# Two-deep score banks for the windowed pairs of phase 2, with moved filler matmuls and an early Exp on ScalarE

A Trainium2 kernel in raw Bass, reviewed for correctness before it was run.

## The reference

~~~python
import jax
import jax.numpy as jnp
from jax import lax
import numpy as np
D_MODEL = 1024
BATCH = 1
SEQ = 128
DEPTH = 2
DEC_BATCH = 1
DEC_SEQ = 512
PAST_LEN = 128
GRID_W = 64
HEAD_DIM = 64
MLA_HEADS = 8
MLA_Q_LORA = 256
MLA_KV_LORA = 128
MLA_NOPE = 64
MLA_ROPE = 32
MLA_V = 64
SWA_HEADS = 4
SWA_KV_HEADS = 2
SWA_GROUP = SWA_HEADS // SWA_KV_HEADS
SWA_WINDOW = 128
SWA_BLOCK = 128
NA_HEADS = 4
NA_KH_MAX = 8
NA_KW = 16
N_GROUPS = 4
EXPERTS_PER_GROUP = 4
N_EXPERTS = N_GROUPS * EXPERTS_PER_GROUP
EXPERT_FF = 256
TOP_K = 2
N_MOD = 6
Q_BLOCK = 128
ROPE_THETA = 10000.0
EPS = 1e-6
MASK_VALUE = -1e30
MLA_SCALE = (MLA_NOPE + MLA_ROPE) ** -0.5
HEAD_SCALE = HEAD_DIM ** -0.5
MIX_WIDTH = MLA_HEADS * MLA_V + SWA_HEADS * HEAD_DIM + NA_HEADS * HEAD_DIM
IN_SWA = (SWA_HEADS + 2 * SWA_KV_HEADS) * HEAD_DIM
IN_NA = 3 * NA_HEADS * HEAD_DIM
D_IN = MLA_Q_LORA + MLA_KV_LORA + MLA_ROPE + IN_SWA + IN_NA
kernel_name = 'hybrid_dit_mla_swa_na_hmoe_step'
def rmsnorm(x, g):
    xf = x.astype(jnp.float32)
    y = xf * lax.rsqrt(jnp.mean(xf * xf, axis=-1, keepdims=True) + EPS)
    return (y * g.astype(jnp.float32)).astype(x.dtype)
def rope_1d(x, pos):
    half = x.shape[-1] // 2
    inv_freq = ROPE_THETA ** (-jnp.arange(half, dtype=jnp.float32) / half)
    ang = pos[:, None] * inv_freq[None, :]
    shape = (1, pos.shape[0]) + (1,) * (x.ndim - 3) + (half,)
    cos = jnp.cos(ang).reshape(shape).astype(x.dtype)
    sin = jnp.sin(ang).reshape(shape).astype(x.dtype)
    x1, x2 = x[..., :half], x[..., half:]
    return jnp.concatenate([x1 * cos - x2 * sin, x1 * sin + x2 * cos], axis=-1)
def axial_rope(x):
    t = x.shape[1]
    pos = jnp.arange(t)
    row = (pos // GRID_W).astype(jnp.float32)
    col = (pos % GRID_W).astype(jnp.float32)
    d2 = x.shape[-1] // 2
    return jnp.concatenate([rope_1d(x[..., :d2], row), rope_1d(x[..., d2:], col)], axis=-1)
def modulate(cvec, w_mod_l, b_mod_l):
    m = jnp.einsum('bd,de->be', jax.nn.silu(cvec), w_mod_l) + b_mod_l
    return jnp.split(m[:, None, :], N_MOD, axis=-1)
def mixer_projections(h, w_in_l, g_qa_l, w_uq_l, g_kva_l):
    b, t, _ = h.shape
    p = jnp.einsum('btd,de->bte', h, w_in_l)
    s1 = MLA_Q_LORA
    s2 = s1 + MLA_KV_LORA
    s3 = s2 + MLA_ROPE
    s4 = s3 + IN_SWA
    cq, ckv, kpe, swa, na = jnp.split(p, [s1, s2, s3, s4], axis=-1)
    q_mla = jnp.einsum('btr,re->bte', rmsnorm(cq, g_qa_l), w_uq_l).reshape(b, t, MLA_HEADS, MLA_NOPE + MLA_ROPE)
    ckv = rmsnorm(ckv, g_kva_l)
    q_swa, k_swa, v_swa = jnp.split(swa, [SWA_HEADS * HEAD_DIM, (SWA_HEADS + SWA_KV_HEADS) * HEAD_DIM], axis=-1)
    q_swa = q_swa.reshape(b, t, SWA_HEADS, HEAD_DIM)
    k_swa = k_swa.reshape(b, t, SWA_KV_HEADS, HEAD_DIM)
    v_swa = v_swa.reshape(b, t, SWA_KV_HEADS, HEAD_DIM)
    q_na, k_na, v_na = jnp.split(na, 3, axis=-1)
    q_na = q_na.reshape(b, t, NA_HEADS, HEAD_DIM)
    k_na = k_na.reshape(b, t, NA_HEADS, HEAD_DIM)
    v_na = v_na.reshape(b, t, NA_HEADS, HEAD_DIM)
    return q_mla, ckv, kpe, q_swa, k_swa, v_swa, q_na, k_na, v_na
def mla_expand(ckv, kpe, w_ukv_l):
    b, t, _ = ckv.shape
    kv = jnp.einsum('btc,ce->bte', ckv, w_ukv_l).reshape(b, t, MLA_HEADS, MLA_NOPE + MLA_V)
    k_nope, v = kv[..., :MLA_NOPE], kv[..., MLA_NOPE:]
    k = jnp.concatenate([k_nope, jnp.broadcast_to(kpe[:, :, None, :], (b, t, MLA_HEADS, MLA_ROPE))], axis=-1)
    return k, v
def dense_attention(q, k, v, scale, sink=None):
    b, tq, kh, g, d = q.shape
    nb = tq // Q_BLOCK
    qb = jnp.moveaxis(q.reshape(b, nb, Q_BLOCK, kh, g, d), 1, 0)
    def one_block(q_blk):
        s = jnp.einsum('bqkgd,bskd->bkgqs', q_blk, k).astype(jnp.float32) * scale
        if sink is not None:
            sk = jnp.broadcast_to(sink.astype(jnp.float32)[None, :, :, None, None], s.shape[:-1] + (1,))
            p = jax.nn.softmax(jnp.concatenate([s, sk], axis=-1), axis=-1)[..., :-1]
        else:
            p = jax.nn.softmax(s, axis=-1)
        return jnp.einsum('bkgqs,bskv->bqkgv', p.astype(v.dtype), v)
    o = lax.map(one_block, qb)
    return jnp.moveaxis(o, 0, 1).reshape(b, tq, kh * g * v.shape[-1])
def window_attention(q, k, v, k_ctx, v_ctx, sink, scale):
    b, t, kh, g, d = q.shape
    nb = t // SWA_BLOCK
    qb = q.reshape(b, nb, SWA_BLOCK, kh, g, d)
    def neighbours(a):
        pad = jnp.pad(a, ((0, 0), (SWA_BLOCK, SWA_BLOCK), (0, 0), (0, 0)))
        blk = pad.reshape(b, nb + 2, SWA_BLOCK, kh, a.shape[-1])
        return jnp.concatenate([blk[:, :-2], blk[:, 1:-1], blk[:, 2:]], axis=2)
    kb, vb = neighbours(k), neighbours(v)
    qi = jnp.arange(SWA_BLOCK)
    kj = jnp.arange(3 * SWA_BLOCK)
    rel = kj[None, :] - SWA_BLOCK - qi[:, None]
    kpos = jnp.arange(nb)[:, None, None] * SWA_BLOCK - SWA_BLOCK + kj[None, None, :]
    mask = (jnp.abs(rel)[None] <= SWA_WINDOW) & (kpos >= 0) & (kpos < t)
    s_loc = jnp.einsum('bnqkgd,bnskd->bnkgqs', qb, kb).astype(jnp.float32) * scale
    s_loc = jnp.where(mask[None, :, None, None], s_loc, MASK_VALUE)
    s_ctx = jnp.einsum('bnqkgd,bpkd->bnkgqp', qb, k_ctx).astype(jnp.float32) * scale
    sk = jnp.broadcast_to(sink.astype(jnp.float32)[None, None, :, :, None, None], s_loc.shape[:-1] + (1,))
    p = jax.nn.softmax(jnp.concatenate([s_loc, s_ctx, sk], axis=-1), axis=-1)
    n_loc = 3 * SWA_BLOCK
    n_ctx = k_ctx.shape[1]
    p_loc = p[..., :n_loc].astype(v.dtype)
    p_ctx = p[..., n_loc:n_loc + n_ctx].astype(v.dtype)
    o = jnp.einsum('bnkgqs,bnskv->bnqkgv', p_loc, vb) + jnp.einsum('bnkgqp,bpkv->bnqkgv', p_ctx, v_ctx)
    return o.reshape(b, t, kh * g * v.shape[-1])
def neighbourhood_attention(q, k, v, k_ctx, v_ctx, rpb, scale):
    b, t, h, d = q.shape
    rows = t // GRID_W
    kh = min(NA_KH_MAX, rows)
    r = jnp.arange(rows)
    cidx = jnp.arange(GRID_W)
    row_start = jnp.clip(r - kh // 2, 0, rows - kh)
    key_rows = row_start[:, None] + jnp.arange(kh)[None, :]
    col_start = jnp.clip(cidx - NA_KW // 2, 0, GRID_W - NA_KW)
    col_ok = (cidx[None, :] >= col_start[:, None]) & (cidx[None, :] < col_start[:, None] + NA_KW)
    off_r = key_rows - r[:, None] + NA_KH_MAX - 1
    off_c = jnp.clip(cidx[None, :] - cidx[:, None], -(NA_KW - 1), NA_KW - 1) + NA_KW - 1
    bias = rpb[:, off_r[:, None, :, None], off_c[None, :, None, :]].astype(jnp.float32)
    bias = jnp.where(col_ok[None, None, :, None, :], bias, MASK_VALUE)
    bias = bias.transpose(1, 0, 2, 3, 4).reshape(rows, h, GRID_W, kh * GRID_W)
    qg = q.reshape(b, rows, GRID_W, h, d)
    kg = k.reshape(b, rows, GRID_W, h, d)[:, key_rows].reshape(b, rows, kh * GRID_W, h, d)
    vg = v.reshape(b, rows, GRID_W, h, v.shape[-1])[:, key_rows].reshape(b, rows, kh * GRID_W, h, v.shape[-1])
    s_loc = jnp.einsum('brqhd,brshd->brhqs', qg, kg).astype(jnp.float32) * scale + bias[None]
    s_ctx = jnp.einsum('brqhd,bphd->brhqp', qg, k_ctx).astype(jnp.float32) * scale
    p = jax.nn.softmax(jnp.concatenate([s_loc, s_ctx], axis=-1), axis=-1)
    n_loc = kh * GRID_W
    o = (jnp.einsum('brhqs,brshv->brqhv', p[..., :n_loc].astype(v.dtype), vg)
         + jnp.einsum('brhqp,bphv->brqhv', p[..., n_loc:].astype(v.dtype), v_ctx))
    return o.reshape(b, t, h * v.shape[-1])
def hier_moe(h, w_rg_l, w_re_l, w_gate_l, w_up_l, w_down_l):
    b, t, _ = h.shape
    grp_logits = jnp.einsum('btd,dg->btg', h, w_rg_l).astype(jnp.float32)
    grp_prob = jax.nn.softmax(grp_logits, axis=-1)
    grp_idx = jnp.argmax(grp_logits, axis=-1)
    grp_gate = jnp.max(grp_prob, axis=-1, keepdims=True)
    exp_logits = jnp.einsum('btd,de->bte', h, w_re_l).astype(jnp.float32).reshape(b, t, N_GROUPS, EXPERTS_PER_GROUP)
    grp_onehot = jax.nn.one_hot(grp_idx, N_GROUPS, dtype=jnp.float32)
    exp_logits = jnp.sum(exp_logits * grp_onehot[..., None], axis=2)
    top_val, top_idx = lax.top_k(exp_logits, TOP_K)
    top_w = jax.nn.softmax(top_val, axis=-1) * grp_gate
    expert_id = grp_idx[..., None] * EXPERTS_PER_GROUP + top_idx
    gates = jnp.sum(jax.nn.one_hot(expert_id, N_EXPERTS, dtype=jnp.float32) * top_w[..., None], axis=-2)
    hidden = jax.nn.silu(jnp.einsum('btd,edf->btef', h, w_gate_l)) * jnp.einsum('btd,edf->btef', h, w_up_l)
    hidden = hidden * gates[..., None].astype(hidden.dtype)
    return jnp.einsum('btef,efd->btd', hidden, w_down_l)
def residual_tail(x, heads_out, g1, sh2, sc2, g2, norm2_l, w_out_l, w_rg_l, w_re_l, w_gate_l, w_up_l, w_down_l):
    x = x + g1 * jnp.einsum('bte,ed->btd', heads_out, w_out_l)
    h2 = rmsnorm(x, norm2_l) * (1 + sc2) + sh2
    return x + g2 * hier_moe(h2, w_rg_l, w_re_l, w_gate_l, w_up_l, w_down_l)
def context_layer(x, c_ctx, w_mod_l, b_mod_l, norm1_l, norm2_l, w_in_l, g_qa_l, w_uq_l, g_kva_l, w_ukv_l,
                  sink_l, w_out_l, w_rg_l, w_re_l, w_gate_l, w_up_l, w_down_l):
    b, t, _ = x.shape
    sh1, sc1, g1, sh2, sc2, g2 = modulate(c_ctx[None, :], w_mod_l, b_mod_l)
    h = rmsnorm(x, norm1_l) * (1 + sc1) + sh1
    q_mla, ckv, kpe, q_swa, k_swa, v_swa, q_na, k_na, v_na = mixer_projections(h, w_in_l, g_qa_l, w_uq_l, g_kva_l)
    k_mla, v_mla = mla_expand(ckv, kpe, w_ukv_l)
    o_mla = dense_attention(q_mla[:, :, :, None, :], k_mla, v_mla, MLA_SCALE)
    o_swa = dense_attention(q_swa.reshape(b, t, SWA_KV_HEADS, SWA_GROUP, HEAD_DIM), k_swa, v_swa, HEAD_SCALE,
                            sink_l.reshape(SWA_KV_HEADS, SWA_GROUP))
    o_na = dense_attention(q_na[:, :, :, None, :], k_na, v_na, HEAD_SCALE)
    heads_out = jnp.concatenate([o_mla, o_swa, o_na], axis=-1)
    x = residual_tail(x, heads_out, g1, sh2, sc2, g2, norm2_l, w_out_l, w_rg_l, w_re_l, w_gate_l, w_up_l, w_down_l)
    return x, ckv, kpe, k_swa, v_swa, k_na, v_na
def latent_layer(x, c, ckv_c, kpe_c, kswa_c, vswa_c, kna_c, vna_c, rpb_l,
                 w_mod_l, b_mod_l, norm1_l, norm2_l, w_in_l, g_qa_l, w_uq_l, g_kva_l, w_ukv_l,
                 sink_l, w_out_l, w_rg_l, w_re_l, w_gate_l, w_up_l, w_down_l):
    b, t, _ = x.shape
    sh1, sc1, g1, sh2, sc2, g2 = modulate(c, w_mod_l, b_mod_l)
    h = rmsnorm(x, norm1_l) * (1 + sc1) + sh1
    q_mla, ckv, kpe, q_swa, k_swa, v_swa, q_na, k_na, v_na = mixer_projections(h, w_in_l, g_qa_l, w_uq_l, g_kva_l)
    q_mla = jnp.concatenate([q_mla[..., :MLA_NOPE], axial_rope(q_mla[..., MLA_NOPE:])], axis=-1)
    kpe = axial_rope(kpe[:, :, None, :])[:, :, 0, :]
    k_lat, v_lat = mla_expand(ckv, kpe, w_ukv_l)
    k_ctx, v_ctx = mla_expand(ckv_c, kpe_c, w_ukv_l)
    o_mla = dense_attention(q_mla[:, :, :, None, :], jnp.concatenate([k_lat, k_ctx], axis=1),
                            jnp.concatenate([v_lat, v_ctx], axis=1), MLA_SCALE)
    q_swa = axial_rope(q_swa).reshape(b, t, SWA_KV_HEADS, SWA_GROUP, HEAD_DIM)
    k_swa = axial_rope(k_swa)
    o_swa = window_attention(q_swa, k_swa, v_swa, kswa_c, vswa_c, sink_l.reshape(SWA_KV_HEADS, SWA_GROUP), HEAD_SCALE)
    o_na = neighbourhood_attention(q_na, k_na, v_na, kna_c, vna_c, rpb_l, HEAD_SCALE)
    heads_out = jnp.concatenate([o_mla, o_swa, o_na], axis=-1)
    return residual_tail(x, heads_out, g1, sh2, sc2, g2, norm2_l, w_out_l, w_rg_l, w_re_l, w_gate_l, w_up_l, w_down_l)
def setup_inputs(seed: int = 0) -> dict:
    key = jax.random.key(seed)
    ks = jax.random.split(key, 28)
    def nrm(k, shape, scale=1.0):
        return jax.random.normal(k, shape, jnp.float32) * scale
    return {
        'x_prompt': nrm(ks[0], (BATCH, SEQ, D_MODEL)),
        'x_sample': nrm(ks[1], (DEC_BATCH, DEC_SEQ, D_MODEL)),
        'cache_mla_ckv': nrm(ks[2], (DEC_BATCH, DEPTH, PAST_LEN, MLA_KV_LORA)),
        'cache_mla_kpe': nrm(ks[3], (DEC_BATCH, DEPTH, PAST_LEN, MLA_ROPE)),
        'cache_swa_k': nrm(ks[4], (DEC_BATCH, DEPTH, PAST_LEN, SWA_KV_HEADS, HEAD_DIM)),
        'cache_swa_v': nrm(ks[5], (DEC_BATCH, DEPTH, PAST_LEN, SWA_KV_HEADS, HEAD_DIM)),
        'cache_na_k': nrm(ks[6], (DEC_BATCH, DEPTH, PAST_LEN, NA_HEADS, HEAD_DIM)),
        'cache_na_v': nrm(ks[7], (DEC_BATCH, DEPTH, PAST_LEN, NA_HEADS, HEAD_DIM)),
        'c': nrm(ks[8], (DEC_BATCH, D_MODEL)),
        'c_ctx': nrm(ks[9], (D_MODEL,)),
        'w_mod': nrm(ks[10], (DEPTH, D_MODEL, N_MOD * D_MODEL), 0.5 * D_MODEL ** -0.5),
        'b_mod': nrm(ks[11], (DEPTH, N_MOD * D_MODEL), 0.02),
        'norm1': 1.0 + nrm(ks[12], (DEPTH, D_MODEL), 0.02),
        'norm2': 1.0 + nrm(ks[13], (DEPTH, D_MODEL), 0.02),
        'w_in': nrm(ks[14], (DEPTH, D_MODEL, D_IN), D_MODEL ** -0.5),
        'g_qa': 1.0 + nrm(ks[15], (DEPTH, MLA_Q_LORA), 0.02),
        'w_uq': nrm(ks[16], (DEPTH, MLA_Q_LORA, MLA_HEADS * (MLA_NOPE + MLA_ROPE)), MLA_Q_LORA ** -0.5),
        'g_kva': 1.0 + nrm(ks[17], (DEPTH, MLA_KV_LORA), 0.02),
        'w_ukv': nrm(ks[18], (DEPTH, MLA_KV_LORA, MLA_HEADS * (MLA_NOPE + MLA_V)), MLA_KV_LORA ** -0.5),
        'swa_sink': nrm(ks[19], (DEPTH, SWA_HEADS)),
        'na_rpb': nrm(ks[20], (DEPTH, NA_HEADS, 2 * NA_KH_MAX - 1, 2 * NA_KW - 1), 0.1),
        'w_out': nrm(ks[21], (DEPTH, MIX_WIDTH, D_MODEL), MIX_WIDTH ** -0.5),
        'w_router_grp': nrm(ks[22], (DEPTH, D_MODEL, N_GROUPS), D_MODEL ** -0.5),
        'w_router_exp': nrm(ks[23], (DEPTH, D_MODEL, N_EXPERTS), D_MODEL ** -0.5),
        'w_gate': nrm(ks[24], (DEPTH, N_EXPERTS, D_MODEL, EXPERT_FF), D_MODEL ** -0.5),
        'w_up': nrm(ks[25], (DEPTH, N_EXPERTS, D_MODEL, EXPERT_FF), D_MODEL ** -0.5),
        'w_down': nrm(ks[26], (DEPTH, N_EXPERTS, EXPERT_FF, D_MODEL), EXPERT_FF ** -0.5),
        'norm_final': 1.0 + nrm(ks[27], (D_MODEL,), 0.02),
    }
def reference(x_prompt, x_sample, cache_mla_ckv, cache_mla_kpe, cache_swa_k, cache_swa_v, cache_na_k, cache_na_v,
              c, c_ctx, w_mod, b_mod, norm1, norm2, w_in, g_qa, w_uq, g_kva, w_ukv, swa_sink, na_rpb, w_out,
              w_router_grp, w_router_exp, w_gate, w_up, w_down, norm_final):
    xp, xs = x_prompt, x_sample
    new_ckv, new_kpe, new_ks, new_vs, new_kn, new_vn = [], [], [], [], [], []
    for l in range(DEPTH):
        shared = (w_mod[l], b_mod[l], norm1[l], norm2[l], w_in[l], g_qa[l], w_uq[l], g_kva[l], w_ukv[l],
                  swa_sink[l], w_out[l], w_router_grp[l], w_router_exp[l], w_gate[l], w_up[l], w_down[l])
        xp, ckv, kpe, ks_, vs_, kn_, vn_ = context_layer(xp, c_ctx, *shared)
        new_ckv.append(ckv)
        new_kpe.append(kpe)
        new_ks.append(ks_)
        new_vs.append(vs_)
        new_kn.append(kn_)
        new_vn.append(vn_)
        xs = latent_layer(xs, c, cache_mla_ckv[:, l], cache_mla_kpe[:, l], cache_swa_k[:, l], cache_swa_v[:, l],
                          cache_na_k[:, l], cache_na_v[:, l], na_rpb[l], *shared)
    y_prompt = rmsnorm(xp, norm_final)
    y_sample = rmsnorm(xs, norm_final)
    return (y_prompt, y_sample, jnp.stack(new_ckv, axis=1), jnp.stack(new_kpe, axis=1), jnp.stack(new_ks, axis=1),
            jnp.stack(new_vs, axis=1), jnp.stack(new_kn, axis=1), jnp.stack(new_vn, axis=1))
_drawn_inputs = setup_inputs
def setup_inputs(seed=0):
    import zlib
    import numpy as np
    out = dict(_drawn_inputs(seed))
    spreads = {}
    factors = {'cache_mla_ckv': 5.09,
     'cache_mla_kpe': 7.331,
     'cache_swa_k': 4.556,
     'cache_swa_v': 3.866,
     'cache_na_k': 3.364,
     'cache_na_v': 2.788,
     'norm1': 2.991,
     'norm2': 3.988,
     'g_qa': 8.0,
     'g_kva': 3.027,
     'swa_sink': 64.0,
     'na_rpb': 8.0,
     'norm_final': 9.396}
    for name, (base, spread) in spreads.items():
        noise = np.random.default_rng([zlib.crc32(name.encode()), seed]).standard_normal(out[name].shape)
        drawn = base * np.exp(spread * noise) if base else spread * noise
        out[name] = jnp.asarray(drawn.astype(out[name].dtype))
    for name, factor in factors.items():
        out[name] = (out[name] * factor).astype(out[name].dtype)
    return out
~~~

## The kernel before

This version passed the check below.

Parts that the change does not touch are left out, as marked.

~~~python
from contextlib import ExitStack
import numpy as np
import concourse.bass as bass
from concourse import mybir
F32 = mybir.dt.float32
BF16 = mybir.dt.bfloat16
I32 = mybir.dt.int32
U32 = mybir.dt.uint32
ALU = mybir.AluOpType
ACT = mybir.ActivationFunctionType
AX = mybir.AxisListType
P = 128
D = 1024
KD = D // P
DEPTH = 2
SEQ = 128
DEC = 512
TILES = 5
KVT = 6
TOK = TILES * P
KEYS = KVT * P
GRID_W = 64
EPS = 1e-6
NE = 16
FF = 256
MLA_H, NOPE, ROPE, MV = 8, 64, 32, 64
QK = NOPE + ROPE
NOVF = 9
CAP = P
ROOM = TOK
SLOTS = NE * ROOM
RW = 24
MLA_SCALE = float(QK) ** -0.5
HEAD_SCALE = 0.125
NEG = -3.0e38
PROJ = [4 * i + 8 for i in range(TILES)]
DEEP = 4
LAST = TILES - 1
OUT = 0
TURN0 = [2, 2, 2, 2, 1]
TURN1 = [3, 3, 3, 3, 2]
ROUTE = [4, 4, 4, 4, 3]
POS = [6, 6, 6, None, 4]
PLACE = [6, 6, 6, 5, None]
FAR = 65536.0
LATE = [[2, 2], [2, 2, 2, 1, 1]]
LATE_LIST = [[(i, e) for i, n in enumerate(late) for e in range(2 - n, 2)] for late in LATE]
LATE_BANK = [[0, 2], [0, 4, 6, 2, 0]]
WHOLE = [[], [2, 4]]
ORDER = [4, 0, 1, 2, 3]
AT = [ORDER.index(t) for t in range(TILES)]
MOD_AT = (3, 10, 17)
CHUNKS = [(0, 416), (416, 384), (800, 512), (1312, 384)]
C_CQ, C_CKV, C_KPE, C_QS, C_KS, C_QN, C_KN = 0, 256, 384, 416, 672, 800, 1056
PW = 1312
RPB_ROW = 64
# ... lines 57 to 85 left out
def program(nc, t_in, t_out):
    with ExitStack() as ctx:
        def sb(name, shape, dt=F32):
            return ctx.enter_context(nc.sbuf_tensor(name, shape, dt))
        def sem(name):
            return ctx.enter_context(nc.semaphore(name))
        xbuf = nc.dram_tensor("x_rows", (TOK, D), F32).ap()
        mods = nc.dram_tensor("mods", (2, 6 * D), F32).ap()
        slots = nc.dram_tensor("slots", (SLOTS, D), F32).ap()
# ... lines 95 to 129 left out
        ARENA = 21184
# ... lines 131 to 163 left out
        BIAS = ARENA - 4 * 960
        bias, o = place(BIAS, 4, 960)
        pb2, o = place3(A1, DEEP, 2, 648)
        pt2a, o = place(o, 3, 640)
        pt2 = [[big[:, 0:640], pt2a[:, 0]], [pt2a[:, 1], pt2a[:, 2]]]
# ... lines 169 to 173 left out
        rq, o = place(o, 2, 256)
        pb4 = ring[:, 0:5120].rearrange("p (a b n) -> p a b n", a=DEEP, b=2)
        pt4a, o = place(A3, 4, 640)
        pt4 = [[pt4a[:, 0], pt4a[:, 1]], [pt4a[:, 2], pt4a[:, 3]]]
# ... lines 178 to 198 left out
        WEIGHTS = ARENA - 2048 - 6144
# ... lines 200 to 246 left out
        soon_y = [[[big[:, 0:D], mrow[:, 0:2, :].rearrange("p a b -> p (a b)")], [dn2[:, 0:D], dn2[:, D:2 * D]]],
                  [[ring[:, (2 * i + j) * D:(2 * i + j + 1) * D] for j in range(2)] for i in range(TILES)]]
        stat = {n: sb("st_" + n, [P, 8]) for n in ("mx", "m2", "nm", "sm", "es", "ri")}
        ps = ctx.enter_context(nc.psum_tensor("ps", [P, 8, 512], F32))
        def two(b, n=1024):
            return ps[:, b:b + 2, :].rearrange("p a b -> p (a b)")[:, 0:n]
        S = [Lane(sem(f"s{i}_full"), sem(f"s{i}_free")) for i in range(2)]
        T = Lane(sem("t_full"), sem("t_free"))
        O = Lane(sem("o_full"), sem("o_free"))
        M = Lane(sem("m_full"), sem("m_free"))
# ... lines 257 to 274 left out
        rpb_in, bias_done, sink_set = sem("rpb_in"), sem("bias_done"), sem("sink_set")
        nmax_done, q_done = sem("nmax_done"), sem("q_done")
        res_done, xs_out = sem("res_done"), sem("xs_out")
        rx1, rx1_done, rx2, rx2_done = (sem(n) for n in ("rx1", "rx1_done", "rx2", "rx2_done"))
# ... lines 279 to 321 left out
        def pair_list(phase):
            out = []
            if phase == 2:
                for c in range(2):
                    for t in range(4):
                        lo, hi = max(t - 1, 0), min(t + 1, 3)
                        m0 = {0: 1, 1: 0, 2: 0, 3: 4}[t] * P
                        n = hi - lo + 2
                        out.append(dict(kind="swa", heads=(c, c + 2), t=t, c=c, chunk=4 + c, n=n,
                                        k=[(0, lo * P, (hi + 1) * P), ((n - 1) * P, 4 * P, 5 * P)],
                                        mask=[cst["swa"][:, m0:m0 + n * P]] * 2, v=[*range(lo, hi + 1), 4]))
                for c in range(2):
                    for t in range(4):
                        j0 = (7 - 2 * t) * 64
                        out.append(dict(kind="na", heads=(2 * c, 2 * c + 1), t=t, c=c, chunk=6 + c, n=5,
                                        k=[(0, 0, 512), (512, 512, 640)],
                                        mask=[bias[:, 2 * c + h, j0:j0 + 512] for h in range(2)], v=[*range(5)]))
                for c in range(2):
                    out.append(dict(kind="swa", heads=(c, c + 2), t=4, c=c, chunk=4 + c, n=1, k=[(0, 640, 768)],
                                    mask=[cst["swa"][:, P:2 * P]] * 2, v=[5]))
                for c in range(2):
                    out.append(dict(kind="ctx", heads=(2 * c, 2 * c + 1), t=4, c=c, chunk=6 + c, n=1, k=[(0, 640, 768)],
                                    mask=[cst["swa"][:, P:2 * P]] * 2, v=[5]))
            else:
                for t in ORDER:
                    for c in range(4):
                        keys = [(0, 640, 768)] if t == 4 else [(0, 0, 512), (512, 512, 640)]
                        out.append(dict(kind="mla", heads=(2 * c, 2 * c + 1), t=t, c=c, chunk=c, n=1 if t == 4 else 5,
                                        k=keys, v=[5] if t == 4 else [*range(5)]))
            return out
        PAIRS = {2: pair_list(2), 4: pair_list(4)}
        SINKS = sum(2 * (pr["kind"] == "swa") for pr in PAIRS[2])
        PBASE = {2: 0, 4: 2 * len(PAIRS[2])}
        PPL = 2 * (len(PAIRS[2]) + len(PAIRS[4]))
        STEPS = {2: len(PAIRS[2]) + 4, 4: PROJ[-1] + POS[LAST] + 2}
        pb = {2: pb2, 4: pb4}
        pt = {2: pt2, 4: pt4}
        def queries(pr, h):
            if pr["kind"] == "mla":
                return qT[0:QK, pr["heads"][h], pr["t"] * P:(pr["t"] + 1) * P]
            q = qs if pr["kind"] == "swa" else qn
            return q[64 * h:64 * h + 64, pr["c"], pr["t"] * P:(pr["t"] + 1) * P]
        def keys(pr, h, lo, hi):
            if pr["kind"] == "mla":
                return kT[0:QK, pr["heads"][h], lo:hi]
            if pr["kind"] == "swa":
                return ksT[64 * h:64 * h + 64, lo:hi]
            return knT[64 * h:64 * h + 64, pr["c"], lo:hi]
        def value_rows(pr, h, j):
            if pr["kind"] == "mla":
                return v_mla[:, j, pr["heads"][h] * 64:pr["heads"][h] * 64 + 64]
            at = 64 * h if pr["kind"] == "swa" else 128 + 64 * pr["heads"][h]
            return v_loc[:, j, at:at + 64]
        def column(p, h):
            return slice(2 * (p % 4) + h, 2 * (p % 4) + h + 1)
        def split(phase, n):
            return (n, 0) if n == 1 or phase == 2 else (3, n - 3)
        block = ctx.enter_context(nc.Block())
        @block.tensor
        def _(pe):
            def transpose(out, in_):
                return pe.transpose(out, in_, ident)
            def spin(b, n):
                for _ in range(n):
                    pe.matmul(ps[:, b, 0:256], zeros[:, 0:P], zeros[:, :], start=True, stop=True)
            def mod_group(L, g, ks=range(KD)):
                first = (L, g) == (0, 0)
                if ks[0] == 0:
                    M.take(pe, ("mod", L, g))
                if first:
                    pe.wait_ge(mod0_in[ks[0] // 2], 64)
                else:
                    pe.wait_ge(mod_in[ks[0] // 4], 64 * mod_no(L, g))
                for k in ks:
                    for i in range(4):
                        mm = pe.matmul(ps[32 * i:32 * i + 32, 7, :], sc[:, k, :], (slot0 if first else slot)[i][:, k, :],
                                       start=(k == 0), stop=(k == KD - 1), tile_position=(0, 32 * i))
                if ks[-1] == KD - 1:
                    mm.then_inc(M.full, 1)
                elif not first:
                    mm.then_inc(mod_half, 1)
            def mod_columns(L):
# ... lines 404 to 409 left out
                M.take(pe, ("mc2", L, g))
                pe.wait_ge(mods_done, 3 * L + g + 1)
                for c in range(4):
                    mm = transpose(ps[:, 7, c * P:(c + 1) * P], mrow[:, g, c * P:(c + 1) * P])
                mm.then_inc(M.full, 1)
            def shift_logits(L):
                M.take(pe, ("bw", L))
                pe.wait_ge(mc2_done, 2 * (L + 1))
                for kind in range(2):
                    for k in range(KD):
                        mm = pe.matmul(ps[:, 7, kind * RW:(kind + 1) * RW], modc2[:, kind, 0, k:k + 1].broadcast_to([P, P]),
                                       wr[:, k, :], start=(k == 0), stop=(k == KD - 1), skip_group_check=True)
                mm.then_inc(M.full, 1)
            def attention(L, phase):
                pairs = PAIRS[phase]
                base = PPL * L + PBASE[phase]
                def scores(p, halves):
                    pr = pairs[p]
                    parts = pr["k"][::-1] if pr["kind"] == "na" else pr["k"]
                    for h in halves:
                        if phase == 4:
                            S[h].take(pe, ("s", L, phase, p))
                            continue
                        S[h].take(pe, ("s", L, phase, p), frees=0, fulls=2 if pr["kind"] == "na" else 1)
                        if p:
                            pe.wait_ge(nmax_done, base + 2 * (p - 1) + h + 1)
                    for n, (at, lo, hi) in enumerate(parts):
                        for h in halves:
                            mm = pe.matmul(two(2 * h)[:, at:at + hi - lo], queries(pr, h), keys(pr, h, lo, hi),
                                           start=(at % 512 == 0), stop=True, skip_group_check=True)
                            if n == len(parts) - 1 or pr["kind"] == "na":
                                mm.then_inc(S[h].full, 1)
                def turn(p, h):
                    n = pairs[p]["n"]
                    a, d = split(phase, n)
                    T.take(pe, ("p", L, phase, p, h), frees=2 if d else 1)
                    pe.wait_ge(pn_done, base + 2 * p + h + 1)
                    for j in range(n):
                        o = two(4)[:, j * P:(j + 1) * P] if j < a else ps[:, 5, (j - a) * P:(j - a + 1) * P]
                        mm = transpose(o, pb[phase][:, p % DEEP, h, j * P:(j + 1) * P])
                    mm.then_inc(T.full, 1)
                def values(p):
                    pr = pairs[p]
                    O.take(pe, ("o", L, phase, p))
                    pe.wait_ge(T.free, T.freed[("p", L, phase, p, 1)])
                    for j in range(pr["n"]):
                        for h in range(2):
                            mm = pe.matmul(ps[64 * h:64 * h + 64, 6, 0:P], value_rows(pr, h, pr["v"][j]),
                                           pt[phase][p % 2][h][:, j * P:(j + 1) * P],
                                           start=(j == 0), stop=(j == pr["n"] - 1))
                    mm.then_inc(O.full, 1)
                for s in range(STEPS[phase]):
                    turning = 3 <= s < len(pairs) + 3
                    if phase == 4:
                        ranks(L, s - 1)
                    if phase == 2:
                        if turning:
                            turn(s - 3, 0)
                        if s == 3:
                            spin(7, 3)
                        if s < len(pairs):
                            scores(s, (0, 1))
                        if s < 2:
                            spin(7, 4)
                        if turning:
                            turn(s - 3, 1)
                        if s == len(pairs) + 1:
                            pe.wait_ge(nmax_done, base + 2 * len(pairs))
                        if s > len(pairs):
                            spin(3, 1)
                    else:
                        for h in range(2):
                            if s < len(pairs):
                                scores(s, (h,))
                                if s == 0:
                                    spin(7, 2)
                            if turning:
                                turn(s - 3, h)
                    if 4 <= s < len(pairs) + 4:
                        values(s - 4)
                    if phase == 2:
                        for g, at in enumerate(MOD_AT):
                            if s in (at, at + 1) and (g < 2 or L < DEPTH - 1):
                                ks = range(4 * (s - at), 4 * (s - at) + 4)
                                mod_group(L + g // 2, (g + 1) % 3, ks)
                        for g in (1, 2):
                            if s == MOD_AT[g - 1] + 3:
                                mod_columns2(L, g)
# ... lines 498 to 530 left out
            def first_rows(L, i, half):
                if i == 0:
                    pe.wait_ge(S[half].free, S[half].freed[("s", L, 4, len(PAIRS[4]) - 1)])
                pe.wait_ge(oh_done, TILES * L + i + 1)
                pe.wait_ge(h_done, h2_no(L, i))
# ... lines 536 to 542 left out
            def beside(L, s):
                for i in range(TILES):
# ... lines 545 to 561 left out
                    if n in (OUT, OUT + 1):
# ... lines 563 to 567 left out
                        last = 4 * i + 3
                        assert PAIRS[4][last]["t"] == t
                        pe.wait_ge(O.free, O.freed[("o", L, 4, last)])
                        for k in range(KD):
# ... lines 572 to 596 left out
            for quarter in range(4):
# ... lines 598 to 601 left out
                if quarter < 3:
                    spin(3, 6)
            mod_columns(0)
            spin(3, 5)
            for L in range(DEPTH):
                def turn_context():
# ... lines 608 to 615 left out
                def turn_proj(i):
                    q = proj[:, i % 2, :]
                    T.take(pe, ("xp", L, i), frees=2)
                    pe.wait_ge(post_done, TILES * L + i + 1)
                    for n, at in enumerate((C_CQ, C_CQ + P, C_CKV)):
                        transpose(ps[:, 4, n * P:(n + 1) * P], q[:, at:at + P])
                    transpose(ps[0:ROPE, 4, 384:512], q[:, C_KPE:C_KPE + ROPE])
                    for n, at in enumerate((C_QS, C_QS + P, C_KS)):
                        mm = transpose(ps[:, 5, n * P:(n + 1) * P], q[:, at:at + P])
                    mm.then_inc(T.full, 1)
                    O.take(pe, ("xn", L, i))
                    pe.wait_ge(S[1].free, S[1].freed[("in", L, i)])
                    for n, at in enumerate((C_QN, C_QN + P, C_KN, C_KN + P)):
                        mm = transpose(ps[:, 6, n * P:(n + 1) * P], q[:, at:at + P])
                    mm.then_inc(O.full, 1)
                if L > 0:
                    spin(7, 1)
                    turn_entry(L, 0)
                    spin(7, 3)
                for s in range(TILES + 1):
                    if s < TILES:
# ... lines 637 to 652 left out
                    if s >= 1:
                        turn_proj(s - 1)
                spin(7, 3)
                meet(pe, "pe")
                attention(L, 2)
                spin(3, 2)
                meet(pe, "pe")
                pe.wait_ge(small_in, 48 * (L + 1))
# ... lines 661 to 690 left out
                pe.wait_ge(M.free, M.freed[("uv", L, TILES)])
                spin(7, 3)
                meet(pe, "pe")
                attention(L, 4)
# ... lines 695 to 828 left out
        def _(sp):
# ... lines 830 to 864 left out
            for L in range(DEPTH):
# ... lines 866 to 916 left out
                for i in range(TILES):
                    t = ORDER[i]
                    for half in range(2):
# ... lines 920 to 928 left out
                        if (i, half) == (LAST, 0):
                            for h in range(2):
                                sp.wait_ge(S[h].full, S[h][("s", L, 4, len(PAIRS[4]) - 1)])
                            for kind in (1, 0):
                                row_load(rowG2[:, kind, :], 5, kind, g2_in)
# ... lines 934 to 955 left out
                with sp.Fori(1, NE // 4) as quad:
                    for q in range(4):
# ... lines 958 to 962 left out
                        sp.wait_ge(e_d, E0 + e - 3)
                        for n, w in enumerate(("w_gate", "w_up")):
                            sp.dma_start(w_gu[q][:, n], t_in[w][L][bass.ds(e, 1)].rearrange(
                                "o (p k) n -> (o p) k n", k=KD)).then_inc(ew_in[q], 16)
# ... lines 967 to 987 left out
                with sp.If(n_ov > 0):
                    sp.wait_ge(e_d, E0 + NE)
                    for c in range(NOVF):
# ... lines 991 to 994 left out
                        sp.dma_start(xg[:, 0, :], slots[bass.ds(row, P), :]).then_inc(ov[L]["x"], 16)
                        for n, w in enumerate(("w_gate", "w_up")):
                            sp.dma_start(w_gu[3][:, n], t_in[w][L][bass.ds(e, 1)].rearrange(
                                "o (p k) n -> (o p) k n", k=KD)).then_inc(ov[L]["w"], 16)
# ... lines 999 to 1009 left out
        def _(act):
            def attention(L, phase):
                pairs = PAIRS[phase]
                base = PPL * L + PBASE[phase]
                def exps(p, h):
                    pr, w, col = pairs[p], pairs[p]["n"] * P, column(p, h)
                    buf = pb[phase][:, p % DEEP, h, :]
                    act.wait_ge(nmax_done, base + 2 * p + h + 1)
                    if pr["kind"] == "swa":
                        act.wait_ge(sink_set, SINKS * L + sum(2 * (r["kind"] == "swa") for r in pairs[:p]) + h + 1)
                    if phase == 4 and p >= DEEP:
                        act.wait_ge(T.full, T[("p", L, phase, p - DEEP, h)])
                    if phase == 2:
                        w += int(pr["kind"] == "swa")
                        act.activation(buf[:, 0:w], buf[:, 0:w], ACT.Exp, bias=stat["nm"][:, col], scale=-1.0,
                                       accum_out=stat["sm"][:, col]).then_inc(ex_done, 1)
                    else:
                        act.activation(buf[:, 0:w], two(2 * h, w), ACT.Exp, bias=stat["nm"][:, col], scale=1.0,
                                       accum_out=stat["sm"][:, col]).then_inc(S[h].free, 1)
                def copy(p, h):
                    n = pairs[p]["n"]
                    a, d = split(phase, n)
                    act.wait_ge(T.full, T[("p", L, phase, p, h)])
                    if p >= 2:
                        act.wait_ge(O.full, O[("o", L, phase, p - 2)])
                    act.activation(pt[phase][p % 2][h][:, 0:a * P], two(4, a * P), ACT.Copy).then_inc(T.free, 1)
                def outputs(p):
                    pr = pairs[p]
# ... lines 1038 to 1114 left out
            for L in range(DEPTH):
# ... lines 1116 to 1141 left out
                        act.activation(proj[:, i % 2, C_QN:C_QN + 512], ps[:, 2, :], ACT.Copy)
                        act.activation(v_loc[:, kv, :], ps[:, 3, 0:384], ACT.Copy).then_inc(S[1].free, 1)
                    if s >= 1:
                        for i in ([5, 0] if s == 1 else [s - 1]):
                            kv = 4 if i == 5 else (5 if ORDER[i] == 4 else ORDER[i])
                            k0 = kv * P
                            act.wait_ge(T.full, T[("xp", L, i)])
                            if i < 5:
                                t0 = ORDER[i] * P
                                act.activation(cqT[:, :, t0:t0 + P], ps[:, 4, 0:256].rearrange("p (k n) -> p k n", k=2), ACT.Copy)
                                act.activation(ckvT[:, k0:k0 + P], ps[:, 4, 256:384], ACT.Copy)
                            else:
                                act.activation(ckvT[:, k0:k0 + P], ps[:, 4, 0:P], ACT.Copy)
                            act.activation(kpeT[0:ROPE, k0:k0 + P], ps[0:ROPE, 4, 384:512], ACT.Copy).then_inc(T.free, 1)
                            act.wait_ge(O.full, O[("xn", L, i)])
                            kn = ps[:, 6, 256:512] if i < 5 else ps[:, 6, 0:256]
                            if i < 5:
                                act.activation(qn[:, :, t0:t0 + P], ps[:, 6, 0:256].rearrange("p (k n) -> p k n", k=2),
                                               ACT.Copy, scale=HEAD_SCALE)
                            act.activation(knT[:, :, k0:k0 + P], kn.rearrange("p (k n) -> p k n", k=2),
                                           ACT.Copy).then_inc(O.free, 1)
                if L > 0:
                    act.wait_ge(x7_out[TILES - 1], 16 * L)
                meet(act, "act")
                attention(L, 2)
                meet(act, "act")
                for i in range(TILES + 1):
                    if i < TILES:
                        act.wait_ge(T.full, T[("uq", L, i)])
                        if i >= 2:
                            act.wait_ge(S[i % 2].full, S[i % 2][("qt", L, i - 2)])
                        act.activation(qt[:, i % 2, :], two(4, 768), ACT.Copy, scale=MLA_SCALE).then_inc(T.free, 1)
                    if i in (1, 3):
                        act.wait_ge(S[1].full, S[1][("uk", L, i)])
                        act.activation(kT[0:64, 2 * i, :], two(2, 768)[0:64], ACT.Copy)
                        act.activation(kT[0:64, 2 * i + 1, :], two(2, 768)[64:128], ACT.Copy).then_inc(S[1].free, 1)
                    if i % 2 == 0:
                        act.wait_ge(O.full, O[("uv", L, i)])
                        act.activation(v_mla[:, i, :], ps[:, 6, :], ACT.Copy).then_inc(O.free, 1)
                    if i >= 1 and (i - 1) % 2 == 0:
                        t0 = ORDER[i - 1] * P
                        act.wait_ge(S[0].full, S[0][("qt", L, i - 1)])
                        act.activation(qT[0:QK, :, t0:t0 + P], two(0)[0:QK].rearrange("p (h n) -> p h n", h=8),
                                       ACT.Copy).then_inc(S[0].free, 1)
                meet(act, "act")
                attention(L, 4)
                act.wait_ge(rx1, L + 1)
                act.activation(r_ge, r_gd, ACT.Exp).then_inc(rx1_done, 1)
                act.wait_ge(rx2, L + 1)
                act.activation(r_e2, r_d2, ACT.Exp).then_inc(rx2_done, 1)
                E0 = NE * L
                def x_copy(e, b, early):
# ... lines 1194 to 1224 left out
                if L == DEPTH - 1:
                    for i in range(TILES):
                        if i in WHOLE[L]:
                            act.wait_ge(late_full, 4 * L + 2 * i + 2)
                            src = two(LATE_BANK[L][i])
                        else:
                            act.wait_ge(comb_done, TILES * L + (0, 1, None, 2)[i] + 1)
# ... lines 1232 to 1237 left out
        def _(pool):
# ... lines 1239 to 1245 left out
            def gather(L, i, d1, d2):
                for j, dst in enumerate((d1, d2)):
                    at = j * TILES + ORDER[i]
                    pool.indirect_dma_start(dst, None, slots,
                                            bass.IndirectOffsetOnAxis(ap=sidx[:, at:at + 1], axis=0)).then_inc(y_in[i], 16)
            def soon(L, i, done):
                for j, dst in enumerate(soon_y[L][i]):
                    at = j * TILES + ORDER[i]
                    pool.indirect_dma_start(dst, None, slots, bass.IndirectOffsetOnAxis(ap=sidx[:, at:at + 1], axis=0),
                                            bounds_check=(NE - LATE[L][i]) * ROOM - 1, oob_is_err=False).then_inc(done, 16)
            def soon_again(L, i, done):
                for j, dst in enumerate(soon_y[L][i]):
                    at = j * TILES + ORDER[i]
                    pool.indirect_dma_start(dst, None, slots,
# ... lines 1260 to 1282 left out
            for L in range(DEPTH):
# ... lines 1284 to 1310 left out
                mad = cst["madd"].unsqueeze(1).broadcast_to([P, 15, 64])
                for p, pr in enumerate(PAIRS[2]):
                    if pr["kind"] == "swa":
                        at = pr["n"] * P
                        for h in range(2):
                            if p >= DEEP:
                                pool.wait_ge(T.full, T[("p", L, 2, p - DEEP, h)])
                            pool.tensor_copy(pb2[:, p % DEEP, h, at:at + 1],
                                             sink[:, pr["heads"][h]:pr["heads"][h] + 1]).then_inc(sink_set, 1)
                    if 2 <= p < 6:
# ... lines 1321 to 1332 left out
                def first_weights():
                    pool.wait_ge(T.full, T[("p", L, 4, len(PAIRS[4]) - 1, 1)])
                    for n, w in enumerate(("w_gate", "w_up")):
                        pool.dma_start(w_gu[0][:, n], t_in[w][L][0].rearrange("(p k) n -> p k n", k=KD)).then_inc(first_in, 16)
                    pool.dma_start(w_dn[0], t_in["w_down"][L][0].rearrange("(p k) n -> p k n", k=2)).then_inc(first_in, 16)
# ... lines 1338 to 1410 left out
        def _(dve):
            TT, TS, STT = dve.tensor_tensor, dve.tensor_scalar, dve.scalar_tensor_tensor
# ... lines 1413 to 1518 left out
            def attention(L, phase):
                pairs = PAIRS[phase]
                base = PPL * L + PBASE[phase]
                def maximum(p, h):
                    w, nm = pairs[p]["n"] * P, stat["nm"][:, column(p, h)]
                    dve.wait_ge(S[h].full, S[h][("s", L, phase, p)])
                    dve.tensor_reduce(nm, two(2 * h, w), AX.X, ALU.max, negate=True).then_inc(nmax_done, 1)
                def masked(p):
                    pr, w, kept = pairs[p], pairs[p]["n"] * P, [0, 0]
                    for h in range(2):
                        if p >= DEEP:
                            dve.wait_ge(T.full, T[("p", L, phase, p - DEEP, h)])
                        if pr["kind"] == "na":
                            dve.wait_ge(S[h].full, S[h][("s", L, phase, p)] - 1)
                            steps["dve"] += 1
                            kept[h] = steps["dve"]
                            TS(pb[phase][:, p % DEEP, h, 512:640], two(2 * h)[:, 512:640], -1.0, -NEG, ALU.mult, ALU.min,
                               accum_out=stat["m2"][:, column(p, h)]).then_inc(step["dve"], 1)
                    if pr["kind"] == "na":
                        w = 512
                    for h in range(2):
                        least = -NEG
                        dve.wait_ge(S[h].full, S[h][("s", L, phase, p)])
                        if pr["kind"] == "swa":
                            least = sink[:, pr["heads"][h]:pr["heads"][h] + 1]
                        if pr["kind"] == "na":
                            dve.wait_ge(bias_done, 4 * L + pr["heads"][h] + 1)
                            dve.wait_ge(step["dve"], kept[h])
                            least = stat["m2"][:, column(p, h)]
                        dve.tensor_tensor_reduce(pb[phase][:, p % DEEP, h, 0:w], two(2 * h, w), pr["mask"][h], -1.0, least,
                                                 ALU.add, ALU.min, stat["nm"][:, column(p, h)]).then_inc(nmax_done, 1)
                def copy(p, h):
                    a, d = split(phase, pairs[p]["n"])
                    if d:
                        dve.wait_ge(T.full, T[("p", L, phase, p, h)])
                        if p >= 2:
                            dve.wait_ge(O.full, O[("o", L, phase, p - 2)])
                        dve.tensor_copy(pt[phase][p % 2][h][:, a * P:(a + d) * P], ps[:, 5, 0:d * P]).then_inc(T.free, 1)
                def normalise(p):
                    w = pairs[p]["n"] * P
                    if phase == 2:
                        dve.wait_ge(ex_done, len(pairs) * 2 * L + 2 * p + 2)
                    else:
                        for h in range(2):
                            dve.wait_ge(S[h].free, S[h].freed[("s", L, phase, p)])
                    two_cols = slice(2 * (p % 4), 2 * (p % 4) + 2)
                    then(dve, "dve", dve.reciprocal(stat["ri"][:, two_cols], stat["sm"][:, two_cols]))
                    for h in range(2):
                        buf = pb[phase][:, p % DEEP, h, 0:w]
                        TS(buf, buf, stat["ri"][:, column(p, h)], None, ALU.mult).then_inc(pn_done, 1)
                for s in range(STEPS[phase] + 1):
                    turning = 3 <= s < len(pairs) + 3
                    if phase == 4 and s == 2:
                        shift_logits(L)
# ... lines 1573 to 1587 left out
                    if phase == 2:
                        for g, at in enumerate(MOD_AT):
                            if s == at + 2 and (g < 2 or L < DEPTH - 1):
                                mod_rows(L + g // 2, (g + 1) % 3)
# ... lines 1592 to 1715 left out
            for L in range(DEPTH):
# ... lines 1717 to 1777 left out
                for i in range(TILES + 1):
                    if i in (0, 2):
                        dve.wait_ge(S[0].full, S[0][("uk", L, i)])
                        dve.tensor_copy(kT[0:64, 2 * i, :], two(0, 768)[0:64])
                        dve.tensor_copy(kT[0:64, 2 * i + 1, :], two(0, 768)[64:128]).then_inc(S[0].free, 1)
                    if i % 2 == 1:
                        dve.wait_ge(M.full, M[("uv", L, i)])
# ... lines 1785 to 1803 left out
                    if i >= 1 and (i - 1) % 2 == 1:
                        t0 = ORDER[i - 1] * P
                        dve.wait_ge(S[1].full, S[1][("qt", L, i - 1)])
                        dve.tensor_copy(qT[0:QK, :, t0:t0 + P], two(2)[0:QK].rearrange("p (h n) -> p h n", h=8)).then_inc(S[1].free, 1)
                meet(dve, "dve")
                attention(L, 4)
# ... lines 1810 to 1857 left out
                go(dve.tensor_reduce(r_ctl[:, 1 + NOVF:1 + 2 * NOVF], r_row, AX.X, ALU.add))
                TS(r_ctl[:, 1:1 + NOVF], r_ctl[:, 1:1 + NOVF], float(NE - 1), None, ALU.min)
                go(STT(r_ctl[:, 1 + NOVF:1 + 2 * NOVF], cst["chunk"], float(P), r_ctl[:, 1 + NOVF:1 + 2 * NOVF],
                       ALU.mult, ALU.add))
                go(TS(r_ctl[:, 1 + NOVF:1 + 2 * NOVF], r_ctl[:, 1 + NOVF:1 + 2 * NOVF], float(P), float(SLOTS - P),
                      ALU.add, ALU.min))
                dve.tensor_copy(ctl[:, 0:1 + 2 * NOVF], r_ctl).then_inc(ctl_done, 1)
                dve.wait_ge(rx1_done, L + 1)
# ... lines 1866 to 1908 left out
                with dve.If(n_ov > 0):
                    dve.wait_ge(ys_out[0], 8 * (E0 + NE))
                    with dve.Fori(0, NOVF) as c:
# ... lines 1912 to 1916 left out
                        dve.wait_ge(ov[L]["d"], n)
                        TT(yb[:, 0, :], two(2), rowG2[:, 0, :], ALU.mult).then_inc(ov[L]["y"], 1)
                    for r in range(L + 1):
                        last = dve.memset(late_round(L, r), 0.0)
# ... lines 1921 to 1926 left out
                def final(i):
                    if i == 0:
                        dve.wait_ge(nrm_in, 16 * (DEPTH + 1))
                    dve.wait_ge(fin_rs, i + 1)
                    src = two(LATE_BANK[L][i]) if i in WHOLE[L] else x7[:, i, :]
                    STT(x7[:, i, :], src, rsd[:, 24 + i:25 + i], nrm[:, :], ALU.mult, ALU.mult).then_inc(fin_done, 1)
                if L == DEPTH - 1:
# ... lines 1934 to 1949 left out
HEAD = P + 2 * DEPTH * KD
CONSTS = [("ident", P), ("n1", DEPTH * KD), ("n2", DEPTH * KD), ("upper", P), ("madd", 64), ("swa", 7 * P),
          ("cos32", 128), ("sin32", 128), ("cos64", 256), ("sin64", 256), ("less", NE * NE), ("w4", 4),
          ("first", NE), ("group", NE), ("expert", NE), ("pad", RW), ("chunk", NOVF), ("chunk_at", NE * 4), ("slot_at", NE)]
def constants(norm1, norm2):
# ... lines 1955 to 1960 left out
    far, none = np.float32(-1e30), np.zeros((P, P), np.float32)
    before = np.where(key >= query, 0, far)
    after = np.where(key <= query, 0, far)
    c = {
        "ident": np.eye(P), "n1": norm1.reshape(DEPTH, KD, P).transpose(2, 0, 1), "n2": norm2.reshape(DEPTH, KD, P).transpose(2, 0, 1),
        "upper": query < key,
        "madd": np.where(ok, 0, far),
        "swa": np.concatenate([before, none, after, none, before, none, none], 1),
        "less": np.broadcast_to((np.arange(NE)[None, :] < np.arange(NE)[:, None]).reshape(1, -1), (P, NE * NE)),
        "w4": np.broadcast_to(np.arange(4, 0, -1), (P, 4)),
# ... lines 1971 to 1992 left out
def kernel(**inputs):
# ... lines 1994 to 2023 left out
    for n, a in flat.items():
        arrays["in_" + n] = a = np.ascontiguousarray(a)
        t_in[n] = nc.dram_tensor("in_" + n, a.shape, mybir.dt.from_np(a.dtype), kind="ExternalInput").ap()
    outs = {"y_prompt": (SEQ, D), "y_sample": (DEC, D), "ckv": (DEPTH, SEQ, 128), "kpe": (DEPTH, SEQ, 32),
            "ks": (DEPTH, SEQ, 128), "vs": (DEPTH, SEQ, 128), "kn": (DEPTH, SEQ, 256), "vn": (DEPTH, SEQ, 256)}
    for n, shape in outs.items():
        t_out[n] = nc.dram_tensor("out_" + n, shape, F32, kind="ExternalOutput").ap()
# ... lines 2031 to 2037 left out
~~~

## The change

The eight sliding-window pairs that open phase 2 need at most 512 score columns per head, so one PSUM bank holds each. Alternating between the two banks of a head's lane lets TensorE compute pair p+1 while VectorE still masks and reduces pair p. The neighbourhood pairs' scores span both banks, and from the first neighbourhood pair on the old one-pair-behind wait returns. The filler matmuls move to steps 1 and 2, and a one-column Exp before the attention brings in the activation table ahead of the first real exponent.

~~~diff
--- before.py
+++ after.py
@@ -375,8 +375,11 @@
         def column(p, h):
             return slice(2 * (p % 4) + h, 2 * (p % 4) + h + 1)
         def split(phase, n):
             return (n, 0) if n == 1 or phase == 2 else (3, n - 3)
+        WIDE = min(p for p, pr in enumerate(PAIRS[2]) if pr["kind"] == "na")
+        def score_bank(phase, p, h):
+            return 2 * h + (p % 2 if phase == 2 and p < WIDE else 0)
         block = ctx.enter_context(nc.Block())
         @block.tensor
         def _(pe):
             def transpose(out, in_):
@@ -430,13 +433,14 @@
                         if phase == 4:
                             S[h].take(pe, ("s", L, phase, p))
                             continue
                         S[h].take(pe, ("s", L, phase, p), frees=0, fulls=2 if pr["kind"] == "na" else 1)
-                        if p:
-                            pe.wait_ge(nmax_done, base + 2 * (p - 1) + h + 1)
+                        before = p - 2 if p < WIDE else p - 1
+                        if before >= 0:
+                            pe.wait_ge(nmax_done, base + 2 * before + h + 1)
                     for n, (at, lo, hi) in enumerate(parts):
                         for h in halves:
-                            mm = pe.matmul(two(2 * h)[:, at:at + hi - lo], queries(pr, h), keys(pr, h, lo, hi),
+                            mm = pe.matmul(two(score_bank(phase, p, h))[:, at:at + hi - lo], queries(pr, h), keys(pr, h, lo, hi),
                                            start=(at % 512 == 0), stop=True, skip_group_check=True)
                             if n == len(parts) - 1 or pr["kind"] == "na":
                                 mm.then_inc(S[h].full, 1)
                 def turn(p, h):
@@ -468,10 +472,10 @@
                         if s == 3:
                             spin(7, 3)
                         if s < len(pairs):
                             scores(s, (0, 1))
-                        if s < 2:
-                            spin(7, 4)
+                        if s in (1, 2):
+                            spin(7, 6 - 2 * s)
                         if turning:
                             turn(s - 3, 1)
                         if s == len(pairs) + 1:
                             pe.wait_ge(nmax_done, base + 2 * len(pairs))
@@ -1162,8 +1166,9 @@
                                            ACT.Copy).then_inc(O.free, 1)
                 if L > 0:
                     act.wait_ge(x7_out[TILES - 1], 16 * L)
                 meet(act, "act")
+                act.activation(stat["es"][:, 0:1], stat["es"][:, 0:1], ACT.Exp)
                 attention(L, 2)
                 meet(act, "act")
                 for i in range(TILES + 1):
                     if i < TILES:
@@ -1544,9 +1549,9 @@
                         if pr["kind"] == "na":
                             dve.wait_ge(bias_done, 4 * L + pr["heads"][h] + 1)
                             dve.wait_ge(step["dve"], kept[h])
                             least = stat["m2"][:, column(p, h)]
-                        dve.tensor_tensor_reduce(pb[phase][:, p % DEEP, h, 0:w], two(2 * h, w), pr["mask"][h], -1.0, least,
+                        dve.tensor_tensor_reduce(pb[phase][:, p % DEEP, h, 0:w], two(score_bank(phase, p, h), w), pr["mask"][h], -1.0, least,
                                                  ALU.add, ALU.min, stat["nm"][:, column(p, h)]).then_inc(nmax_done, 1)
                 def copy(p, h):
                     a, d = split(phase, pairs[p]["n"])
                     if d:
~~~

## The check

The check is the build for the chip, then a run in the instruction-level simulator with its race detector on. The run must end, and the outputs must be finite and agree with the reference within bounds. The ways it can end:

A. it passes
B. a data race: two accesses to the same memory (SBUF, PSUM or DRAM) that nothing orders, a PSUM bank conflict among them
C. a semaphore race: a wait that different increments can meet, or an increment or clear that is not ordered with a wait and can change what the wait sees
D. deadlock or hang: instructions wait on each other for ever, whether the build finds the cycle, the simulator stops, or the run times out
E. NaN or inf turns up in an output or on the way
F. wrong values: finite, but they differ from the reference by more than the check allows
G. a read of memory that was never written or still holds another tile's data, or an access out of bounds
H. the build refuses the kernel: no space, an operand or instruction that the hardware rules do not allow, or a check of the builder such as low-precision accumulation
I. the chip stops the program with an error

## The review, before the run

**Bank map.** `WIDE` is 8: two values of c times four tiles come before the first "na" pair.
- For p < 8, `score_bank` gives banks 0/1 for head 0 and 2/3 for head 1.
- The widest windowed pair has n = 4. Its parts are columns 0:384 and 384:512, so it fills exactly one bank.
- `two(3)` nominally spans banks 3 and 4, but every slice stays at or below column 512, so T's bank 4 is not touched.

**Written bits.** The part at column 0 has `start=True` and clears the bits of its bank. The part at `(n-1)*P` has no start and overwrites clear columns. This is the old behaviour, applied per bank.

**PE write against DVE read.**
- Pairs 0 and 1 need no new wait, because they use different banks. `S[h].take` and the preceding `meet` cover earlier users of all four banks.
- Pair 2 waits for `base+1` and `base+2`, which are the two reductions of pair 0 on banks 0 and 2.
- Pair 3 waits for `base+3` and `base+4`, for banks 1 and 3.
- Pair 8 has `before = 7` and waits for `base+15` and `base+16`. All four banks are then drained before the 640-column scores begin.
- Pairs 16 to 19 are past `WIDE`, so they use bank `2*h` and the p-1 wait. Safe.

**Readers.**
- `masked` uses the same `score_bank`.
- The `two(2 * h)[:, 512:640]` read happens only for "na" pairs, where `score_bank` is `2*h`.
- `maximum` and the PSUM form of `exps` run only in phase 4, where the bank is unchanged.

**Counts.** Each (p, h) still increments `nmax_done` once, from DVE alone. `S[h].full` still rises by one, or by two for "na", from PE alone, and `fulls` agrees. Running one pair further ahead cannot satisfy a wait with the wrong increment.

**pb2 and the statistics columns.** Reuse at distance four is still guarded by `T.full` of pair p-4, reached only after that pair was normalised.

**Deadlock.** Below `WIDE`, scores of step s need reductions of s-2, weaker than before; from there on they need those of s-1, as before. `turn(s-3)` still needs `pn_done` of s-3. No cycle.

**Fillers.** `spin(7, 6 - 2 * s)` gives 4 at s=1 and 2 at s=2. Bank 7 gets its first real use in phase 2 at `MOD_AT[0] = 3`, and a filler already ran at s=3. Safe. `spin(3, 1)` still follows the wait for all 40 reductions.

**The early Exp.** `act.activation(stat["es"][:, 0:1], stat["es"][:, 0:1], ACT.Exp)` has an input as well as an output.
- `stat["es"]` is its own SBUF tensor, `st_es`, allocated by the `sb("st_" + n, [P, 8])` comprehension, which writes nothing.
- The attention code shown writes `nm`, `m2`, `sm` and `ri`, never `es`.
- The sink, whose exponent the name suggests, now travels as an extra column of `pb2` and as `least` in the reduction. `es` therefore looks like a leftover.
- The change adds no memset.
- If no omitted line fills it, the layer 0 trip reads 128 never-written values, which the simulator holds as NaN. The instruction then writes exp(NaN) back to the same column.
- No shown line consumes the result, so the outputs themselves would stay right. The risk is the read itself.
- If some omitted line does initialise it, for example to zero, the two trips give 1 and then e, which is harmless.
- `zeros` would have been a safer input if its existing initialisation is ordered before this read.

This line deserves the least trust. It is the only suspicion that no shown line closes. The main remaining ways to pass are an omitted initialisation or a simulator that tolerates the unused NaN.

Chances: A 0.29, B 0.03, C 0.01, D 0.01, E 0.21, F 0.02, G 0.41, H 0.01, I 0.01.

Forecast: G.

## The result

The version read memory that it had not written, or went out of bounds.

~~~text
RuntimeError: Attempt to read data for sbuf tensor st_es (id: 34) accessed memory that's uninitialized
~~~

## The repair

A later version passed the same check. Against the failing version:

~~~diff
--- before.py
+++ after.py
@@ -1161,19 +1161,19 @@
                             kn = ps[:, 6, 256:512] if i < 5 else ps[:, 6, 0:256]
                             if i < 5:
                                 act.activation(qn[:, :, t0:t0 + P], ps[:, 6, 0:256].rearrange("p (k n) -> p k n", k=2),
                                                ACT.Copy, scale=HEAD_SCALE)
                             act.activation(knT[:, :, k0:k0 + P], kn.rearrange("p (k n) -> p k n", k=2),
                                            ACT.Copy).then_inc(O.free, 1)
                 if L > 0:
                     act.wait_ge(x7_out[TILES - 1], 16 * L)
                 meet(act, "act")
-                act.activation(stat["es"][:, 0:1], stat["es"][:, 0:1], ACT.Exp)
+                act.activation(stat["es"][:, 0:1], zeros[:, 0:1], ACT.Exp)
                 attention(L, 2)
                 meet(act, "act")
                 for i in range(TILES + 1):
                     if i < TILES:
                         act.wait_ge(T.full, T[("uq", L, i)])
                         if i >= 2:
                             act.wait_ge(S[i % 2].full, S[i % 2][("qt", L, i - 2)])
                         act.activation(qt[:, i % 2, :], two(4, 768), ACT.Copy, scale=MLA_SCALE).then_inc(T.free, 1)
                     if i in (1, 3):
~~~

## Why

**The fault.** The line the change adds in front of phase 2 takes the same column as output and as input:

`act.activation(stat["es"][:, 0:1], stat["es"][:, 0:1], ACT.Exp)`

`stat["es"]` is the SBUF tensor `st_es`, made by `stat = {n: sb("st_" + n, [P, 8]) for n in ("mx", "m2", "nm", "sm", "es", "ri")}`. That call reserves the bytes and writes nothing. The attention code writes `nm`, `m2`, `sm` and `ri`. No printed line of the kernel before the change reads or writes `es`, and the change adds no memset.

**How the message comes about.**
1. In trip `L` = 0, ScalarE passes `meet(act, "act")` and starts the one-column Exp.
2. Each element of an activation's input is read before its result can be written. The input is 128 partitions by one column of `st_es`.
3. No printed line has written it, and the simulator refuses the read: "Attempt to read data for sbuf tensor st_es (id: 34) accessed memory that's uninitialized".

The message names the tensor but neither the instruction nor the trip. The trip follows from the line itself: had it got through at `L` = 0, it would have written the column, and the read at `L` = 1 would have found it initialised. The run stops at the read, before any NaN could reach an output, so the result is G and not E.

**The repair.** It changes one operand: the input becomes `zeros[:, 0:1]`, and the output stays `stat["es"][:, 0:1]`. `st_es` is then only written by this line, and writing a tensor that was never initialised is legal. If `zeros` holds zeros, as its name says, the Exp puts 1 into the column, in both trips.

`zeros` already holds data by then. TensorE reads all of it as matmul operands in `spin`, first in the quarter loop ahead of `for L in range(DEPTH)`, and reaches its own `meet(pe, "pe")` before `attention(L, 2)`. The lines that fill `zeros` and the body of `meet` are left out, so the order from the fill to ScalarE's read cannot be quoted. The repaired version passed with the race detector on.

This is a cure and not a way round the checker: the instruction now has a defined input and a defined result. A memset of `st_es`, ordered before the Exp, should also do (not run).

**What has nothing to do with it.** The repaired version keeps the rest of the change: `WIDE` and `score_bank`, the `before = p - 2 if p < WIDE else p - 1` wait, the moved `spin(7, 6 - 2 * s)` and the masked reduction's new bank. It passes, so none of these was a second fault that the check can see.

**What is not settled.** Whether some left-out line also uses `st_es` is unknown; if one writes it, it had not filled this column before this read. No timing is shown, so whether the early Exp brings the table load forward as meant is open.

## On a chip

Probably only the checker objects: on a chip the Exp would run on whatever bits the column holds, and no printed line reads the result. This rests on the code, and on the Trainium skill's page "ScalarE: Activation LUTs", by which NaN and infinite inputs to exp map to set results; no chip run is shown.

## The review in hindsight

The review named the line and chose G, and both were right. The deciding step was to treat the warm-up Exp as a read: it "has an input as well as an output", the allocation "writes nothing", and "The change adds no memset". Its exoneration of the score banks is borne out by the repaired run, which keeps them.

One weakness, clear only with the message in hand, is the weight left on E and A. It listed "a simulator that tolerates the unused NaN" as a way to pass, and traced exp(NaN) being written back. Under a checker that refuses reads of unwritten memory the run stops at the read, whether or not the result is used. With that known, of its two ways to pass the initialisation in a left-out line is the one that deserved weight.

## What to carry to other kernels

A dummy instruction added for its side effect, such as an early activation meant to bring in a table, still reads its input operand. Check that operand for a write ordered before the first trip; using one tensor as both output and input does not initialise it. A tensor that is allocated but that no live code reads or writes can serve as a scratch output and is a bad input: take the input from a constant, and check that its fill is ordered before the read. The repair takes `zeros`.
